# A change to a kernel

A Trainium2 kernel in Tile for eight cores. Each change is traced through the code before it is run; then its result is given, and at the end why.

## The inputs

From the reference program:

~~~python
D_MODEL = 1024
BATCH = 1
SEQ = 1024
DEPTH = 1
CTX_LEN = 256
GRID_W = 64
EPS = 1e-6
N_MOD = 6
A_WIDTH = D_MODEL
A_GROUPS = 8
A_GROUP_DIM = A_WIDTH // A_GROUPS
A_CHUNK = 128
B_HEADS = 4
B_DK = D_MODEL // 2 // B_HEADS
B_DV = D_MODEL // B_HEADS
B_QK_WIDTH = B_HEADS * B_DK
B_V_WIDTH = B_HEADS * B_DV
GATE_RANK = 16
GATE_TEMP = 16.0
GLA_CHUNK = 64
D_FF = ((8 * D_MODEL // 3 + 255) // 256) * 256
IN_SIZES = (A_WIDTH, A_WIDTH, B_QK_WIDTH, B_QK_WIDTH, B_V_WIDTH, B_V_WIDTH,
            GATE_RANK, GATE_RANK, D_MODEL, D_MODEL)
kernel_name = "hybrid_gmlp_gla_diffusion_block"
_first_inputs = setup_float32
_narrow_inputs = setup_float32
~~~

The reference program's inputs, by name, type and shape, before any split over the cores:

~~~text
x: bfloat16 [1, 1024, 1024]
c: bfloat16 [1, 1024]
ctx: bfloat16 [1, 256, 1024]
c_ctx: bfloat16 [1024]
w_ada: bfloat16 [1, 1024, 6144]
b_ada: bfloat16 [1, 6144]
norm1_g: bfloat16 [1, 1024]
w_in: bfloat16 [1, 1024, 7200]
ln_v_g: bfloat16 [1, 1024]
ln_v_b: bfloat16 [1, 1024]
w_spatial: bfloat16 [1, 8, 128, 128]
b_spatial: bfloat16 [1, 8, 128]
w_alpha_f: bfloat16 [1, 16, 512]
b_alpha_f: bfloat16 [1, 512]
w_alpha_b: bfloat16 [1, 16, 512]
b_alpha_b: bfloat16 [1, 512]
gla_norm_g: bfloat16 [1, 1024]
w_branch_a: bfloat16 [1, 1024, 1024]
w_branch_b: bfloat16 [1, 1024, 1024]
w_out: bfloat16 [1, 1024, 1024]
norm2_g: bfloat16 [1, 1024]
w_ffn_in: bfloat16 [1, 1024, 5632]
w_ffn_out: bfloat16 [1, 2816, 1024]
final_norm_g: bfloat16 [1024]
~~~

## The kernel

This version passes the check below. Parts that the changes do not touch are left out, as marked.

~~~python
from contextlib import ExitStack
from concourse import mybir
import concourse.bass as bass
BF = mybir.dt.bfloat16
F32 = mybir.dt.float32
AF = mybir.ActivationFunctionType
ALU = mybir.AluOpType
AX = mybir.AxisListType
ALL8 = ("core_a", "core_b", "hbm")
GROUPS = [list(range(8))]
EPS = 1e-6
N_LAT = 8
N_BLK = 10
def input_shard_spec():
    heads = ("core_a", "core_b")
    return {
        "x": (None, ALL8, None),
        "ctx": (None, ALL8, None),
        "c": (None, ALL8),
        "c_ctx": (ALL8,),
        "w_ada": (None, ALL8, None),
        "ln_v_g": (None, ALL8),
# ... lines 23 to 31 left out
def kernel(tc, ins, outs):
    nc = tc.nc
    pid = nc.sync.partition_id()
    with (
# ... lines 36 to 38 left out
        tc.tile_pool(name="psum", bufs=1, space=bass.MemoryType.PSUM) as pp,
        tc.manual_schedule(engines={mybir.EngineType.PE, mybir.EngineType.SP, mybir.EngineType.Activation}),
        ExitStack() as stack,
        ExitStack() as stackb,
    ):
        wp = stack.enter_context(tc.sbuf_pool(name="phase1", bufs=1, reuse_waits="tile"))
        bp = stackb.enter_context(tc.sbuf_pool(name="phase1b", bufs=1, reuse_waits="tile"))
        def mm_ps(name="mm", dt=F32, shape=(128, 512)):
            return pp.tile(list(shape), dt, name=name, tag="mm", bufs=3)
        xt = cp.tile([128, 1024], BF, name="xt")
        ct = wp.tile([32, 1024], BF, name="ct", tag="qT")
        cc = cp.tile([128, 2], BF, name="cc")
        wada = bp.tile([128, 2048], BF, name="wada", tag="hck")
        wada2 = wp.tile([128, 4096], BF, name="wada2", tag="t8")
        vec = cp.tile([128, 128], BF, name="vec")
        walpha = cp.tile([33, 256], BF, name="walpha")
# ... lines 55 to 59 left out
        nc.vector.memset(vec[:], 0.0)
        nc.gpsimd.memset(walpha[:], 0.0)
        def rows(at, n, ap):
            nc.sync.dma_start(out=vec[at:at + n, :], in_=ap)
        rows(0, 8, ins["norm1_g"][0].rearrange("(a b) -> a b", b=128))
        rows(8, 48, ins["b_ada"][0].rearrange("(a b) -> a b", b=128))
        wina = bp.tile([128, 8, 32], BF, name="wina")
        winv = bp.tile([128, 8, 384], BF, name="winv")
        winq = bp.tile([128, 8, 640], BF, name="winq")
# ... lines 69 to 72 left out
        nc.sync.dma_start(out=walpha[0:16, 0:128], in_=ins["w_alpha_f"][0])
        nc.sync.dma_start(out=walpha[16:32, 128:256], in_=ins["w_alpha_b"][0])
        nc.sync.dma_start(out=walpha[32:33, 0:128], in_=ins["b_alpha_f"][:, :])
        nc.sync.dma_start(out=walpha[32:33, 128:256], in_=ins["b_alpha_b"][:, :])
        nc.sync.dma_start(out=winv[:, :, 128:256], in_=wv[:, :, bass.ds(ow + 3072, 128)])
        nc.sync.dma_start(out=winv[:, :, 256:384], in_=wv[:, :, bass.ds(hd + 2560, 128)])
        lngb = cp.tile([128, 2, 128], BF, name="lngb")
        wsp = cp.tile([128, 128], BF, name="wsp")
        bsp = cp.tile([1, 4, 128], BF, name="bsp")
        wbig = {}
        fgb = cp.tile([128, 1024], BF, name="fgb")
# ... lines 84 to 87 left out
        def load_wfi(pool, after=None):
            j = len(wfi)
            n = fsizes[j]
            t = pool.tile([128, 8, 2, n * 128], BF, name=f"wfi{j}", tag=f"wfi{j % 5}")
            if after is not None:
                nc.gpsimd.tensor_copy(t[0:1, 0, 0, 0:1], after)
            for two in range(2):
                for h in range(2):
                    nc.sync.dma_start(out=t[:, 4 * h:4 * h + 4, two, :],
                                      in_=si[:, 4 * h:4 * h + 4, two, 512 * j:512 * j + n * 128])
            wfi.append(t)
        def load_wfo():
            j = len(wfo)
            n = (8, 8, 6)[j]
            t = hp.tile([128, n, 1024], BF, name=f"wfo{j}", tag=("w_branch_a", "w_branch_b", "w_out")[j])
            for h in range(n // 2):
                nc.sync.dma_start(out=t[:, 2 * h:2 * h + 2, :], in_=so[:, 8 * j + 2 * h:8 * j + 2 * h + 2, :])
            wfo.append(t)
        def gated_loads(after):
            nc.gpsimd.tensor_copy(winv[0:1, 0, 0:1], after)
            nc.sync.dma_start(out=winv[:, :, 0:128], in_=wv[:, :, bass.ds(ow + 1024, 128)])
            for at, col in ((0, hd + 2048), (256, ow + 4096), (128, ow), (384, ow + 5152), (512, ow + 6176)):
                nc.sync.dma_start(out=winq[:, :, at:at + 128], in_=wv[:, :, bass.ds(col, 128)])
            nc.sync.dma_start(out=wada2[:], in_=ins["w_ada"][0][:, 2048:6144])
            nc.sync.dma_start(out=vec[56:64, :], in_=ins["norm2_g"][0].rearrange("(a b) -> a b", b=128))
            nc.sync.dma_start(out=vec[74:75, :], in_=ins["gla_norm_g"][:, :])
            nc.sync.dma_start(out=lngb[:, 0, :], in_=ins["ln_v_g"][0].partition_broadcast(128))
            nc.sync.dma_start(out=lngb[:, 1, :], in_=ins["ln_v_b"][0].partition_broadcast(128))
            nc.sync.dma_start(out=wsp[:], in_=ins["w_spatial"][0, 0])
            for i in range(4):
                nc.sync.dma_start(out=bsp[:, i, :], in_=ins["b_spatial"][0])
            for nm in ("w_branch_a", "w_branch_b", "w_out"):
                t = hp.tile([128, 8, 1024], BF, name=nm, tag=nm)
                src = ins[nm][0].rearrange("(k p) f -> p k f", p=128)
                for h in range(4):
                    nc.sync.dma_start(out=t[:, 2 * h:2 * h + 2, :], in_=src[:, 2 * h:2 * h + 2, :])
                wbig[nm] = t
            nc.sync.dma_start(out=fgb[:], in_=ins["final_norm_g"][:].partition_broadcast(128))
            load_wfi(hp)
        ident = cp.tile([128, 128], BF, name="ident")
        ones = cp.tile([128, 128], BF, name="ones")
        masks = cp.tile([128, 2, 128], BF, name="masks")
        mcum = cp.tile([128, 2, 128], BF, name="mcum")
        msuf = cp.tile([128, 2, 128], BF, name="msuf")
        mtot = cp.tile([128, 3], BF, name="mtot")
        nhalf = cp.tile([128, 8], F32, name="nhalf")
        ssx = cp.tile([128, 2], F32, name="ssx")
# ... lines 135 to 143 left out
        nc.vector.tensor_scalar(msuf[:], masks[:], -1.0, 1.0, op0=ALU.mult, op1=ALU.add)
# ... lines 145 to 149 left out
        nc.vector.memset(mtot[0:64, 2:3], 0.0)
        def powm(out, in_, scale):
            nc.vector.tensor_scalar(out, in_, scale, EPS, op0=ALU.mult, op1=ALU.add)
            nc.gpsimd.tensor_tensor(out, out, nhalf[0:out.shape[0], 0:out.shape[1]], ALU.pow)
        afab = wp.tile([33, 1280], BF, name="afab")
        attm = [wp.tile([128, 8, 128], BF, name=f"attm{d}") for d in range(2)]
        scr = wp.tile([128, 1024], BF, name="scr", tag="e0")
        sil = cp.tile([128, 2], BF, name="sil")
        thc = cp.tile([128, 2], F32, name="thc")
        nc.scalar.activation(thc[:], cc[:], AF.Tanh, scale=0.5)
        nc.gpsimd.tensor_scalar(thc[:], thc[:], 0.5, 0.5, op0=ALU.mult, op1=ALU.add)
        nc.gpsimd.tensor_tensor(sil[:], thc[:], cc[:], ALU.mult)
        nc.scalar.activation(scr[:], xt[:], AF.Square, accum_out=ssx[:, 0:1])
        nc.scalar.activation(scr[0:32, :], ct[:], AF.Square, accum_out=ssx[0:32, 1:2])
        rsx = cp.tile([128, 2], F32, name="rsx")
        powm(rsx[:, 0:1], ssx[:, 0:1], 1.0 / 1024)
        powm(rsx[0:32, 1:2], ssx[0:32, 1:2], 1.0 / 1024)
        xn = wp.tile([128, 1024], BF, name="xn", tag="e1")
        cn = wp.tile([32, 1024], BF, name="cn", tag="e2")
# ... lines 169 to 173 left out
        ada1 = cp.tile([128, 32], F32, name="ada1")
        nc.vector.tensor_copy(ada1[:], psa[:, 0:32])
        psc = pp.tile([128, 8, 128], BF, name="psc", tag="tp", bufs=1)
        for k in range(8):
            nc.tensor.transpose(psc[:, k, 0:32], cn[:, k * 128:(k + 1) * 128], ident[0:32, 0:32])
        hcm = cp.tile([128, 8, 32], BF, name="hcm")
        nc.vector.tensor_copy(hcm[:], psc[:, :, 0:32])
        psx = pp.tile([128, 8, 128], BF, name="psx", tag="mm", bufs=3)
        for k in range(8):
            nc.tensor.transpose(psx[:, k, :], xn[:, k * 128:(k + 1) * 128], ident[:])
        hlm = wp.tile([128, 1024], BF, name="hlm", tag="e3")
        p2 = psx[:].rearrange("p k t -> p (k t)")
        nc.vector.tensor_copy(hlm[:, 0:512], p2[:, 0:512])
        nc.scalar.activation(hlm[:, 512:1024], p2[:, 512:1024], AF.Copy)
        ada1g = cp.tile([128, 8, 32], F32, name="ada1g")
        hc = bp.tile([128, 8, 256], BF, name="hc")
        hl = bp.tile([128, 8, 1024], BF, name="hl")
        with tc.collective(replica_groups=GROUPS, shared_outs=[ada1g[:], hc[:], hl[:]], sems=3) as cl:
# ... lines 192 to 194 left out
            n2 = cl.remote_dma_broadcast_einops(hl[:], hlm[:], remote_sem=cl.sems[2], repeat="R p f -> S p R f")
            cl.wait_inc(cl.sems[0], n0, acquire=[ada1g[:]])
            cl.wait_inc(cl.sems[1], n1, acquire=[hc[:]])
            cl.wait_inc(cl.sems[2], n2, acquire=[hl[:]])
        vecT = cp.tile([128, 128], F32, name="vecT")
        psv = pp.tile([128, 128], BF, name="psv", tag="mm", bufs=3)
        nc.tensor.transpose(psv[:, 0:64], vec[0:64, :], ident[0:64, 0:64])
        nc.vector.tensor_copy(vecT[:, 0:56], psv[:, 0:56])
        nc.gpsimd.memset(afab[32:33, :], 1.0)
        am = cp.tile([128, 16, 2], F32, name="am")
        nc.vector.tensor_reduce(am[:].rearrange("p a b -> p (a b)"), ada1g[:].rearrange("p r f -> p f r"), AX.X, ALU.add)
        gs1 = cp.tile([128, 2, 8], F32, name="gs1")
        sh1 = cp.tile([128, 2, 8], F32, name="sh1")
# ... lines 208 to 211 left out
        hck = bp.tile([128, 8, 256], BF, name="hck", tag="hck")
# ... lines 213 to 221 left out
        def modulate(n):
            for k in range(8):
                o = hl4[:, 4 * n:4 * n + 4, k, :]
                if k in (2, 5):
                    nc.scalar.activation(o, o, AF.Identity, scale=gs1[:, 0, k:k + 1], bias=sh1[:, 0, k:k + 1])
                elif k == 7:
                    nc.gpsimd.tensor_scalar(o, o, gs1[:, 0, k:k + 1], sh1[:, 0, k:k + 1], op0=ALU.mult, op1=ALU.add)
                else:
                    nc.vector.tensor_scalar(o, o, gs1[:, 0, k:k + 1], sh1[:, 0, k:k + 1], op0=ALU.mult, op1=ALU.add)
        for d in range(2):
            nc.gpsimd.memset(attm[d][:], 0.0)
        def proj(w, m, n):
            ps = mm_ps()
            o3 = ps[0:m, :].rearrange("p (r t) -> p r t", r=4)
            for k in range(8):
                nc.tensor.matmul(o3, w[:, k, :], hl4[:, 4 * n:4 * n + 4, k, :], start=(k == 0), stop=(k == 7))
            return ps[0:m, :]
        la = wp.tile([128, N_BLK, 2, 128], BF, name="la")
        vk = wp.tile([128, 2, 256], BF, name="vk")
        vt = wp.tile([128, 8, 256], BF, name="vt")
        kT = wp.tile([128, 1024], BF, name="kT")
        qT = wp.tile([128, 1024], BF, name="qT", tag="qT")
        def zbank(b0):
            ps = pp.tile([128, 512], F32, name="z", tag="kk", bufs=2)
            for i in range(2):
                nc.tensor.matmul(ps[:, i * 256:(i + 1) * 256], afab[:, (b0 + i) * 128:(b0 + i + 1) * 128], walpha[:],
                                 start=True, stop=True)
            nc.scalar.activation(la[:, b0:b0 + 2, :, :].rearrange("p a b c -> p (a b c)"), ps[:], AF.Softplus, scale=-1.0)
        ps = mm_ps()
# ... lines 251 to 253 left out
        ps = mm_ps()
# ... lines 255 to 259 left out
        zbank(0)
        modulate(0)
        modulate(1)
        for n in range(2):
# ... lines 264 to 266 left out
            for i in range(2):
                zbank(2 + 4 * n + 2 * i)
        def proj_v(p):
            ps = mm_ps()
            for r2 in range(2):
                for k in range(8):
                    nc.tensor.matmul(ps[:, r2 * 256:(r2 + 1) * 256], hl4[:, 2 * p + r2, k, :], winv[:, k, 0:256],
                                     start=(k == 0), stop=(k == 7))
            nc.vector.tensor_copy(vt[:, 2 * p:2 * p + 2, :].rearrange("p a b -> p (a b)"), ps[:])
        def vnat(b):
            return vk[:, b, 0:128] if b < 2 else vt[:, b - 2, 128:256]
        proj_v(0)
        tot = pp.tile([128, 2, N_BLK, 2], F32, name="tot", tag="tp", bufs=1)
# ... lines 280 to 282 left out
        ee = cp.tile([128, 2, N_BLK, 2], F32, name="ee")
        nc.scalar.activation(ee[:], tot[:], AF.Exp, scale=-1.0 / 16)
        kst = [wp.tile([128, N_BLK, 128], BF, name=f"kst{d}") for d in range(2)]
        kk = wp.tile([128, 8, 128], BF, name="kk")
        def k_state(b0, bn):
            for d in range(2):
                ps = mm_ps()
                o = ps[:, 0:bn * 128].rearrange("p (b c) -> p b c", b=bn)
                nc.tensor.matmul(o, msuf[:, d, :], la[:, b0:b0 + bn, d, :], start=True, stop=True)
                nc.scalar.activation(kst[d][:, b0:b0 + bn, :], o, AF.Exp, scale=-1.0 / 16)
                src = vk[:, :, 128:256] if b0 == 0 else kk[:, b0 - 2:b0 - 2 + bn, :]
                nc.vector.tensor_tensor(kst[d][:, b0:b0 + bn, :], kst[d][:, b0:b0 + bn, :], src, ALU.mult)
        k_state(0, 2)
        proj_v(1)
        ps = pp.tile([128, 8, 128], BF, name="pst", tag="tp", bufs=1)
# ... lines 298 to 303 left out
        sall = [wp.tile([128, 8, 128], BF, name=f"sall{d}") for d in range(2)]
        tprev = [None, None]
        order = [list(range(10)), [1, 0] + list(range(9, 1, -1))]
        def gla_step(s):
            ps = pp.tile([128, 2, 128], F32, name="kk", tag="kk", bufs=2)
            for d in range(2):
                b = order[d][s]
                if s < 9:
                    nc.tensor.matmul(ps[:, d, :], kst[d][:, b, :], vnat(b), start=True, stop=True)
                if s >= 2:
                    mid = ee[:, d, b, d:d + 1]
                    if d == 0:
                        nc.scalar.activation(sall[d][:, b - 2, :], tprev[d][:], AF.Copy, scale=mid)
                    else:
                        nc.gpsimd.tensor_scalar(sall[d][:, b - 2, :], tprev[d][:], mid, None, op0=ALU.mult)
                if s == 9:
                    continue
                t = rp.tile([128, 128], F32, name=f"T{d}", bufs=3)
                if s == 0:
                    nc.vector.tensor_copy(t[:], ps[:, d, :])
                else:
                    nc.vector.scalar_tensor_tensor(t[:], tprev[d][:], ee[:, d, b, 1 - d:2 - d], ps[:, d, :],
                                                   op0=ALU.mult, op1=ALU.add)
                tprev[d] = t
        qdec = [wp.tile([128, 1024], BF, name=f"qdec{d}", tag=f"e{d}") for d in range(2)]
        kinv = [wp.tile([128, 1024], BF, name=f"kinv{d}", tag=f"e{2 + d}") for d in range(2)]
        def decays(g):
            sl = slice(g * 512, (g + 1) * 512)
            for d in range(2):
                ps = mm_ps()
                for b in range(4):
                    nc.tensor.matmul(ps[:, b * 128:(b + 1) * 128], la[:, 2 + 4 * g + b, d, :], mcum[:, d, :],
                                     start=True, stop=True)
                nc.scalar.activation(qdec[d][:, sl], ps[:], AF.Exp, scale=-1.0 / 16)
                nc.scalar.activation(kinv[d][:, sl], ps[:], AF.Exp, scale=1.0 / 16)
                nc.vector.tensor_tensor(kinv[d][:, sl], kinv[d][:, sl], kT[:, sl], ALU.mult)
        def proj_q(n):
            sl = slice(n * 512, (n + 1) * 512)
            nc.vector.tensor_scalar(qT[:, sl], proj(winq[:, :, 0:128], 128, n), 128.0 ** -0.5, None, op0=ALU.mult)
            for d in range(2):
                nc.vector.tensor_tensor(qdec[d][:, sl], qdec[d][:, sl], qT[:, sl], ALU.mult)
# ... lines 345 to 351 left out
        gv = wp.tile([128, 8, 128], BF, name="gv")
        nc.scalar.activation(gv[:], vt[:, :, 0:128], AF.Gelu)
        bst = cp.tile([128, 8, 6], F32, name="bst")
        for r in range(8):
            nc.vector.bn_stats(bst[:, r, :], gv[:, r, :])
        bstg = cp.tile([128, 8, 48], F32, name="bstg")
        with tc.collective(replica_groups=GROUPS, shared_outs=[bstg[:]], sems=1) as cl:
            n = cl.remote_dma_broadcast_einops(bstg[:], bst[:].rearrange("p a b -> p (a b)"), remote_sem=cl.sems[0],
                                               repeat="R p f -> S p R f")
            cl.wait_inc(cl.sems[0], n, acquire=[bstg[:]])
        proj_q(1)
        gla_step(3)
        def gla_att(d, g):
            ps = mm_ps()
            p3 = ps[:].rearrange("p (a b) -> p a b", a=4)
            h0, h1 = (slice(0, 64), slice(64, 128)) if d == 0 else (slice(64, 128), slice(0, 64))
            for b in range(4):
                bl = 4 * g + b
                kb = kinv[d][:, bl * 128:(bl + 1) * 128]
                qb = qdec[d][:, bl * 128:(bl + 1) * 128]
                nc.tensor.matmul(p3[h0, b, h0], kb[:, h0], qb[:, h0], start=True, stop=True)
                nc.tensor.matmul(p3[:, b, h1], kb, qb[:, h1], start=True, stop=True)
            gl = slice(4 * g, 4 * g + 4)
            for hp_, hf in ((h0, h0), (slice(0, 128), h1)):
                nc.vector.tensor_tensor(attm[d][hp_, gl, hf], p3[hp_, :, hf],
                                        masks[hp_, d:d + 1, hf].to_broadcast([hp_.stop - hp_.start, 4, 64]), ALU.mult)
# ... lines 378 to 381 left out
        ada2 = cp.tile([128, 32], F32, name="ada2")
        nc.vector.tensor_copy(ada2[:], psa[:, 0:32])
        ada2g = cp.tile([128, 8, 32], F32, name="ada2g")
        late = wp.tile([128, 4, 1024], BF, name="late", tag="t8")
        uT, sr, th = late[:, 0, :], late[:, 1, :], late[:, 2, :]
        a2g = [wp.tile([128, 8, 128], BF, name=f"a2g{i}") for i in range(2)]
        a2a = wp.tile([128, 8, 128], BF, name="a2a")
        braw = wp.tile([128, 1024], BF, name="braw")
        psv = pp.tile([128, 128], BF, name="psv2", tag="tp", bufs=1)
        nc.tensor.transpose(psv[:], vec[:], ident[:])
        nc.vector.tensor_copy(vecT[:, 56:76], psv[:, 56:76])
        nc.vector.tensor_scalar(vecT[:, 74:75], vecT[:, 74:75], 0.5, None, op0=ALU.mult)
        def proj_r(n):
            ps = proj(winq[:, :, 256:384], 128, n)
            sl = slice(n * 512, (n + 1) * 512)
            nc.scalar.activation(th[:, sl], ps, AF.Tanh, scale=0.5)
            nc.vector.scalar_tensor_tensor(sr[:, sl], th[:, sl], 1.0, ps, op0=ALU.add, op1=ALU.mult)
        def proj_u(n):
            nc.scalar.activation(uT[:, n * 512:(n + 1) * 512], proj(winq[:, :, 128:256], 128, n), AF.Gelu)
        def proj_g(gi, n):
            ps = proj(winq[:, :, 384 + gi * 128:512 + gi * 128], 128, n)
            tg = rp.tile([128, 512], BF, name="tg")
            nc.scalar.activation(tg[:], ps, AF.Tanh, scale=0.5)
            nc.vector.tensor_scalar(a2g[gi][:, 4 * n:4 * n + 4, :], tg[:].rearrange("p (r t) -> p r t", r=4),
                                    0.5, 0.5, op0=ALU.mult, op1=ALU.add)
        osq = th
        def gla_o(g):
            po = pp.tile([128, 512], F32, name="po", tag="o", bufs=2)
# ... lines 410 to 440 left out
        ps = mm_ps()
        for s in range(8):
            nc.tensor.matmul(ps[:, s:s + 1], osq[:, s * 128:(s + 1) * 128], ones[:, 0:1], start=True, stop=True)
        sso = cp.tile([128, 8], F32, name="sso")
        nc.vector.tensor_copy(sso[:], ps[:, 0:8])
        proj_g(0, 0)
        pst = pp.tile([128, 8, 128], BF, name="pst2", tag="tp", bufs=1)
        nc.tensor.transpose(pst[:, 0, :], wsp[:], ident[:])
        wspT = cp.tile([128, 128], BF, name="wspT")
        nc.vector.tensor_copy(wspT[:], pst[:, 0, :])
        mv = cp.tile([128, 8, 2], F32, name="mv")
# ... lines 452 to 454 left out
        rsv = cp.tile([128, 8], F32, name="rsv")
        powm(rsv[:], mv[:, :, 1], 1.0)
# ... lines 457 to 471 left out
        ad = hp.tile([128, 8, 128], BF, name="ad")
        bd = hp.tile([128, 8, 128], BF, name="bd")
        gd = [hp.tile([128, 8, 128], BF, name=f"gd{i}") for i in range(2)]
        ssd = cp.tile([128, 8, 1], F32, name="ssd")
# ... lines 476 to 478 left out
        with tc.collective(replica_groups=GROUPS, shared_outs=[ada2g[:], ad[:], bd[:], ssd[:], gd[0][:], gd[1][:]],
                           sems=6) as cl:
            waits = []
            a2a_pat = "R P S F -> S P R F"
            n = cl.remote_dma_broadcast_einops(ssd[:], sso[:].unsqueeze(2), remote_sem=cl.sems[0], rearrange=a2a_pat)
            waits.append((cl.sems[0], n, ssd))
            n = cl.remote_dma_broadcast_einops(bd[:], braw[:].rearrange("p (s t) -> p s t", s=8),
                                               remote_sem=cl.sems[1], rearrange=a2a_pat)
            waits.append((cl.sems[1], n, bd))
            n = cl.remote_dma_broadcast_einops(ada2g[:], ada2[:], remote_sem=cl.sems[2], repeat="R p f -> S p R f")
            waits.append((cl.sems[2], n, ada2g))
            n = cl.remote_dma_broadcast_einops(ad[:], a2a[:], remote_sem=cl.sems[3], rearrange=a2a_pat)
            waits.append((cl.sems[3], n, ad))
            for i in range(2):
                n = cl.remote_dma_broadcast_einops(gd[i][:], a2g[i][:], remote_sem=cl.sems[4 + i], rearrange=a2a_pat)
                waits.append((cl.sems[4 + i], n, gd[i]))
            for sem, n, t in waits:
                cl.wait_inc(sem, n, acquire=[t[:]])
        stackb.close()
        stack.close()
        p2 = stack.enter_context(tc.sbuf_pool(name="phase2", bufs=1, reuse_waits="tile"))
        wp = p2
        rso = cp.tile([128, 4], F32, name="rso")
        s3 = ssd[:].rearrange("p (h two) o -> p h (two o)", two=2)
        nc.vector.tensor_tensor(rso[:].unsqueeze(2), s3[:, :, 0:1], s3[:, :, 1:2], ALU.add)
        powm(rso[:], rso[:], 1.0 / 256)
        diag = wp.tile([128, 4, 128], BF, name="diag")
# ... lines 506 to 510 left out
        bT = wp.tile([128, 8, 128], BF, name="bT", tag="m0")
# ... lines 512 to 514 left out
        am2 = cp.tile([128, 32], F32, name="am2")
        nc.vector.tensor_reduce(am2[:], ada2g[:].rearrange("p r f -> p f r"), AX.X, ALU.add)
        nc.vector.tensor_tensor(am2[:], am2[:], vecT[:, 24:56], ALU.add)
        gs2 = cp.tile([128, 8], F32, name="gs2")
        nc.vector.scalar_tensor_tensor(gs2[:], am2[:, 16:24], 1.0, vecT[:, 56:64], op0=ALU.add, op1=ALU.mult)
        yT = wp.tile([128, 8, 128], BF, name="yT")
        ty = wp.tile([128, 8, 128], BF, name="ty", tag="m1")
        def branch(w, src, gate, out, g):
            ps = mm_ps()
            for m in range(4):
                mc = slice((4 * g + m) * 128, (4 * g + m + 1) * 128)
                for k in range(8):
                    nc.tensor.matmul(ps[:, m * 128:(m + 1) * 128], w[:, k, mc], src[:, k, :],
                                     start=(k == 0), stop=(k == 7))
            gl = slice(4 * g, 4 * g + 4)
            nc.vector.tensor_tensor(out[:, gl, :], ps[:].rearrange("p (m t) -> p m t", m=4), gate[:, gl, :], ALU.mult)
        load_wfi(p2, after=gd[1][0:1, 0, 0:1])
# ... lines 532 to 535 left out
        load_wfi(p2)
        load_wfo()
# ... lines 538 to 541 left out
        load_wfo()
        gb = [wp.tile([128, 1024], BF, name=f"gb{i}") for i in range(2)]
        for i in range(2):
            for h in range(2):
                dg = p2.tile([128, 4, 128], BF, name="dg", bufs=2)
                for m in range(4):
                    c = 24 * i + 4 * h + m
                    nc.gpsimd.tensor_scalar(dg[:, m, :], ident[:], am2[:, c:c + 1], None, op0=ALU.mult)
                ps = mm_ps()
                nc.tensor.matmul(ps[:], ones[:], dg[:].rearrange("p a b -> p (a b)"), start=True, stop=True)
                nc.scalar.activation(gb[i][:, h * 512:(h + 1) * 512], ps[:], AF.Copy)
        x1 = wp.tile([128, 1024], F32, name="x1")
        scr2 = wp.tile([128, 512], BF, name="scr2")
        ss2 = cp.tile([128, 4], F32, name="ss2")
        nc.vector.memset(ss2[:], 0.0)
        def residual(out, ps, sl, gate, res, name):
            t = p2.tile([128, 512], F32, name="tres", bufs=2)
            w = sl.stop - sl.start
            nc.vector.tensor_tensor(t[:, 0:w], ps, gate[:, sl], ALU.mult)
            nc.vector.tensor_tensor(out[:, sl], t[:, 0:w], res[:, sl], ALU.add)
        for i, (c0, c1) in enumerate(((0, 512), (512, 768), (768, 1024))):
            sl = slice(c0, c1)
            po = pp.tile([128, 512], F32, name="po2", tag="o", bufs=2)
# ... lines 565 to 568 left out
        r2 = cp.tile([128, 1], F32, name="r2")
        nc.vector.tensor_reduce(r2[:], ss2[:, 0:3], AX.X, ALU.add)
        powm(r2[:], r2[:], 1.0 / 1024)
        xn2 = wp.tile([128, 1024], BF, name="xn2", tag="m1")
        nc.vector.tensor_scalar(xn2[:, 0:512], x1[:, 0:512], r2[:, 0:1], None, op0=ALU.mult)
        nc.scalar.activation(xn2[:, 512:1024], x1[:, 512:1024], AF.Copy, scale=r2[:, 0:1])
        h2 = wp.tile([128, 8, 128], BF, name="h2", tag="m0")
        for k in range(8):
            if k % 2 == 0:
                ps = pp.tile([128, 2, 128], BF, name="psh", tag="mm", bufs=3)
            nc.tensor.transpose(ps[:, k % 2, :], xn2[:, k * 128:(k + 1) * 128], ident[:])
            if k % 2 == 0:
                nc.vector.tensor_scalar(h2[:, k, :], ps[:, 0, :], gs2[:, k:k + 1], am2[:, 8 + k:9 + k],
                                        op0=ALU.mult, op1=ALU.add)
            else:
                nc.scalar.activation(h2[:, k, :], ps[:, 1, :], AF.Identity, scale=gs2[:, k:k + 1],
                                     bias=am2[:, 8 + k:9 + k])
        mid = wp.tile([128, 22, 128], BF, name="mid")
        for j in range(6):
            n = fsizes[j]
            pg = mm_ps()
            pa = pp.tile([128, 512], F32, name="pa", tag="o", bufs=2)
# ... lines 591 to 595 left out
            if j == 0:
                load_wfo()
                load_wfi(hp)
            sg = p2.tile([128, 512], BF, name="sg", bufs=2)
# ... lines 600 to 603 left out
        xo = wp.tile([128, 1024], BF, name="xo")
        ss3 = cp.tile([128, 4], F32, name="ss3")
        nc.vector.memset(ss3[:], 0.0)
        parts = ((0, 512), (512, 768), (768, 1024))
        allo = p2.tile([128, 8, 1024], BF, name="allo", tag="wfi1")
        pall = p2.tile([128, 8192], BF, name="pall", tag="wfi2")
        pieces = [pall[:, 8 * c0:8 * c1].rearrange("p (r c) -> p r c", r=8) for c0, c1 in parts]
        r3 = cp.tile([128, 1], F32, name="r3")
        r3g = cp.tile([128, 8, 1], F32, name="r3g")
        for i, (c0, c1) in enumerate(parts):
            sl = slice(c0, c1)
            po = pp.tile([128, 512], F32, name="acc", tag="kk", bufs=2)
# ... lines 616 to 622 left out
        with tc.collective(replica_groups=GROUPS, shared_outs=pieces + [r3g[:]], sems=4) as cl:
# ... lines 624 to 640 left out
~~~

## The check

Each version is built for the chip and then run in the instruction-level simulator with its race detector on. The run must end, and the outputs must be finite and agree with the reference within bounds. A version can fail by a data race, a semaphore race, a deadlock, NaN or inf, wrong values, a read of memory that it has not written, or a refusal by the build. The simulator fills memory that was never written with NaN and refuses most reads of bytes that still belong to an earlier tile. Tile gives a tile its slot at its first write; tiles of one tag take their slots in the order in which the code first writes them, while other ready work may be reordered; a deadlock over slots is found when the kernel is built. The race detector takes semaphore waits and drains, with what follows from them, as order. Queue order serves between TensorE's matmuls and transposes, except in the row-tile case below; on another engine it does not order a compute instruction's write after an earlier compute instruction's read, whatever the distance. It also counts as data races, when nothing orders them, two engines on one PSUM bank and 32-partition quadrant, reads included; two matmuls from different row tiles of one tiling mode into one bank and quadrant; and two Pool instructions in which different Q7 cores both read or both write the same 16 partitions, the cores being counted from each operand's start partition. A wait on an engine's compute instruction covers its earlier compute instructions. Most reads of SBUF or PSUM bytes last written under another tensor's name are refused, padding included.

## Change 1, to the kernel above

~~~diff
--- before.py
+++ after.py
@@ -37,7 +37,8 @@
         tc.sbuf_pool(name="rot", bufs=2) as rp,
         tc.sbuf_pool(name="shared", bufs=1) as hp,
         tc.tile_pool(name="psum", bufs=1, space=bass.MemoryType.PSUM) as pp,
-        tc.manual_schedule(engines={mybir.EngineType.PE, mybir.EngineType.SP, mybir.EngineType.Activation}),
+        tc.manual_schedule(engines={mybir.EngineType.PE, mybir.EngineType.SP, mybir.EngineType.Activation,
+                                    mybir.EngineType.Pool}),
         ExitStack() as stack,
         ExitStack() as stackb,
     ):
@@ -57,12 +58,8 @@
         nc.scalar.dma_start(out=cc[:, 1:2], in_=ins["c_ctx"][:].unsqueeze(1))
         nc.sync.dma_start(out=wada[:], in_=ins["w_ada"][0][:, 0:2048])
         nc.scalar.dma_start(out=ct[:], in_=ins["ctx"][0])
+        nc.vector.memset(walpha[:], 0.0)
         nc.vector.memset(vec[:], 0.0)
-        nc.gpsimd.memset(walpha[:], 0.0)
-        def rows(at, n, ap):
-            nc.sync.dma_start(out=vec[at:at + n, :], in_=ap)
-        rows(0, 8, ins["norm1_g"][0].rearrange("(a b) -> a b", b=128))
-        rows(8, 48, ins["b_ada"][0].rearrange("(a b) -> a b", b=128))
         wina = bp.tile([128, 8, 32], BF, name="wina")
         winv = bp.tile([128, 8, 384], BF, name="winv")
         winq = bp.tile([128, 8, 640], BF, name="winq")
@@ -70,12 +67,10 @@
         hd = (pid // 2) * 128
         ow = pid * 128
         nc.sync.dma_start(out=wina[:], in_=wv[:, :, 5120:5152])
-        nc.sync.dma_start(out=walpha[0:16, 0:128], in_=ins["w_alpha_f"][0])
-        nc.sync.dma_start(out=walpha[16:32, 128:256], in_=ins["w_alpha_b"][0])
-        nc.sync.dma_start(out=walpha[32:33, 0:128], in_=ins["b_alpha_f"][:, :])
-        nc.sync.dma_start(out=walpha[32:33, 128:256], in_=ins["b_alpha_b"][:, :])
         nc.sync.dma_start(out=winv[:, :, 128:256], in_=wv[:, :, bass.ds(ow + 3072, 128)])
         nc.sync.dma_start(out=winv[:, :, 256:384], in_=wv[:, :, bass.ds(hd + 2560, 128)])
+        nc.sync.dma_start(out=vec[0:8, :], in_=ins["norm1_g"][0].rearrange("(a b) -> a b", b=128))
+        nc.sync.dma_start(out=vec[8:56, :], in_=ins["b_ada"][0].rearrange("(a b) -> a b", b=128))
         lngb = cp.tile([128, 2, 128], BF, name="lngb")
         wsp = cp.tile([128, 128], BF, name="wsp")
         bsp = cp.tile([1, 4, 128], BF, name="bsp")
@@ -122,7 +117,7 @@
                 for h in range(4):
                     nc.sync.dma_start(out=t[:, 2 * h:2 * h + 2, :], in_=src[:, 2 * h:2 * h + 2, :])
                 wbig[nm] = t
-            nc.sync.dma_start(out=fgb[:], in_=ins["final_norm_g"][:].partition_broadcast(128))
+            load_wfi(hp)
             load_wfi(hp)
         ident = cp.tile([128, 128], BF, name="ident")
         ones = cp.tile([128, 128], BF, name="ones")
@@ -141,6 +136,10 @@
                                 fill=0.0, base=0, channel_multiplier=-1)
         nc.gpsimd.affine_select(out=masks[:, 1, :], in_=ones[:], pattern=[[-1, 128]], compare_op=ALU.is_ge,
                                 fill=0.0, base=0, channel_multiplier=1)
+        nc.gpsimd.dma_start(out=walpha[0:16, 0:128], in_=ins["w_alpha_f"][0])
+        nc.gpsimd.dma_start(out=walpha[16:32, 128:256], in_=ins["w_alpha_b"][0])
+        nc.gpsimd.dma_start(out=walpha[32:33, 0:128], in_=ins["b_alpha_f"][:, :])
+        nc.gpsimd.dma_start(out=walpha[32:33, 128:256], in_=ins["b_alpha_b"][:, :])
         nc.vector.tensor_scalar(msuf[:], masks[:], -1.0, 1.0, op0=ALU.mult, op1=ALU.add)
         nc.vector.tensor_copy(mcum[:], masks[:])
         nc.vector.tensor_scalar(mcum[0:64, 0, :], masks[0:64, 0, :], 1.0, None, op0=ALU.subtract)
@@ -151,14 +150,28 @@
         def powm(out, in_, scale):
             nc.vector.tensor_scalar(out, in_, scale, EPS, op0=ALU.mult, op1=ALU.add)
             nc.gpsimd.tensor_tensor(out, out, nhalf[0:out.shape[0], 0:out.shape[1]], ALU.pow)
+        def rsq(out, in_, scale):
+            n = in_.shape[1]
+            v = cp.tile([128, 8], F32, name="rsq_v", bufs=2)
+            y = cp.tile([128, 8], F32, name="rsq_y", bufs=2)
+            a = cp.tile([128, 8], F32, name="rsq_a", bufs=2)
+            v, y, a = v[:, 0:n], y[:, 0:n], a[:, 0:n]
+            nc.vector.tensor_scalar(v, in_, scale, EPS, op0=ALU.mult, op1=ALU.add)
+            nc.vector.tensor_scalar(y.bitcast(mybir.dt.int32), v.bitcast(mybir.dt.int32), -0.5, 1597463007.0,
+                                    op0=ALU.mult, op1=ALU.add)
+            nc.vector.tensor_scalar(v, v, -0.5, None, op0=ALU.mult)
+            for it in range(3):
+                nc.vector.tensor_tensor(a, y, y, ALU.mult)
+                nc.vector.tensor_tensor(a, a, v, ALU.mult)
+                nc.vector.scalar_tensor_tensor(out if it == 2 else y, a, 1.5, y, op0=ALU.add, op1=ALU.mult)
         afab = wp.tile([33, 1280], BF, name="afab")
         attm = [wp.tile([128, 8, 128], BF, name=f"attm{d}") for d in range(2)]
         scr = wp.tile([128, 1024], BF, name="scr", tag="e0")
         sil = cp.tile([128, 2], BF, name="sil")
         thc = cp.tile([128, 2], F32, name="thc")
         nc.scalar.activation(thc[:], cc[:], AF.Tanh, scale=0.5)
-        nc.gpsimd.tensor_scalar(thc[:], thc[:], 0.5, 0.5, op0=ALU.mult, op1=ALU.add)
-        nc.gpsimd.tensor_tensor(sil[:], thc[:], cc[:], ALU.mult)
+        nc.vector.tensor_scalar(thc[:], thc[:], 0.5, 0.5, op0=ALU.mult, op1=ALU.add)
+        nc.vector.tensor_tensor(sil[:], thc[:], cc[:], ALU.mult)
         nc.scalar.activation(scr[:], xt[:], AF.Square, accum_out=ssx[:, 0:1])
         nc.scalar.activation(scr[0:32, :], ct[:], AF.Square, accum_out=ssx[0:32, 1:2])
         rsx = cp.tile([128, 2], F32, name="rsx")
@@ -188,19 +201,23 @@
         ada1g = cp.tile([128, 8, 32], F32, name="ada1g")
         hc = bp.tile([128, 8, 256], BF, name="hc")
         hl = bp.tile([128, 8, 1024], BF, name="hl")
-        with tc.collective(replica_groups=GROUPS, shared_outs=[ada1g[:], hc[:], hl[:]], sems=3) as cl:
+        with tc.collective(replica_groups=GROUPS, shared_outs=[ada1g[:], hc[:], hl[:]], sems=4) as cl:
             n0 = cl.remote_dma_broadcast_einops(ada1g[:], ada1[:], remote_sem=cl.sems[0], repeat="R p f -> S p R f")
             n1 = cl.remote_dma_broadcast_einops(hc[:], hcm[:].rearrange("p k t -> p (k t)"), remote_sem=cl.sems[1],
                                                 repeat="R p f -> S p R f")
-            n2 = cl.remote_dma_broadcast_einops(hl[:], hlm[:], remote_sem=cl.sems[2], repeat="R p f -> S p R f")
+            n2 = cl.remote_dma_broadcast_einops(hl[:, :, 0:512], hlm[:, 0:512], remote_sem=cl.sems[2],
+                                                repeat="R p f -> S p R f")
+            n3 = cl.remote_dma_broadcast_einops(hl[:, :, 512:1024], hlm[:, 512:1024], remote_sem=cl.sems[3],
+                                                repeat="R p f -> S p R f")
             cl.wait_inc(cl.sems[0], n0, acquire=[ada1g[:]])
             cl.wait_inc(cl.sems[1], n1, acquire=[hc[:]])
-            cl.wait_inc(cl.sems[2], n2, acquire=[hl[:]])
+            cl.wait_inc(cl.sems[2], n2, acquire=[hl[:, :, 0:512]])
+            cl.wait_inc(cl.sems[3], n3, acquire=[hl[:, :, 512:1024]])
         vecT = cp.tile([128, 128], F32, name="vecT")
         psv = pp.tile([128, 128], BF, name="psv", tag="mm", bufs=3)
         nc.tensor.transpose(psv[:, 0:64], vec[0:64, :], ident[0:64, 0:64])
         nc.vector.tensor_copy(vecT[:, 0:56], psv[:, 0:56])
-        nc.gpsimd.memset(afab[32:33, :], 1.0)
+        nc.vector.memset(afab[32:33, :], 1.0)
         am = cp.tile([128, 16, 2], F32, name="am")
         nc.vector.tensor_reduce(am[:].rearrange("p a b -> p (a b)"), ada1g[:].rearrange("p r f -> p f r"), AX.X, ALU.add)
         gs1 = cp.tile([128, 2, 8], F32, name="gs1")
@@ -219,17 +236,15 @@
                 nc.vector.tensor_scalar(o, hcv[:, k], gs1[:, 1, k:k + 1], sh1[:, 1, k:k + 1], op0=ALU.mult, op1=ALU.add)
         hl4 = hl[:].rearrange("p r (k t) -> p r k t", k=8)
         gated_loads(gs1[0:1, 0, 0:1])
-        def modulate(n):
-            for k in range(8):
+        def modulate(n, ks):
+            for k in ks:
                 o = hl4[:, 4 * n:4 * n + 4, k, :]
-                if k in (2, 5):
+                if k % 4 == 2:
                     nc.scalar.activation(o, o, AF.Identity, scale=gs1[:, 0, k:k + 1], bias=sh1[:, 0, k:k + 1])
-                elif k == 7:
+                elif k % 4 == 3 and k > 3:
                     nc.gpsimd.tensor_scalar(o, o, gs1[:, 0, k:k + 1], sh1[:, 0, k:k + 1], op0=ALU.mult, op1=ALU.add)
                 else:
                     nc.vector.tensor_scalar(o, o, gs1[:, 0, k:k + 1], sh1[:, 0, k:k + 1], op0=ALU.mult, op1=ALU.add)
-        for d in range(2):
-            nc.gpsimd.memset(attm[d][:], 0.0)
         def proj(w, m, n):
             ps = mm_ps()
             o3 = ps[0:m, :].rearrange("p (r t) -> p r t", r=4)
@@ -257,9 +272,13 @@
                 nc.tensor.matmul(ps[:, b * 256:(b + 1) * 256], hck[:, k, b * 128:(b + 1) * 128], winv[:, k, 128:384],
                                  start=(k == 0), stop=(k == 7))
         nc.vector.tensor_copy(vk[:].rearrange("p a b -> p (a b)"), ps[:])
+        modulate(0, range(4))
+        modulate(1, range(4))
         zbank(0)
-        modulate(0)
-        modulate(1)
+        modulate(0, range(4, 8))
+        modulate(1, range(4, 8))
+        for d in range(2):
+            nc.gpsimd.memset(attm[d][:], 0.0)
         for n in range(2):
             nc.vector.tensor_copy(afab[0:32, 256 + n * 512:768 + n * 512], proj(wina, 32, n))
             ps = proj(winv[:, :, 256:384], 128, n)
@@ -306,10 +325,12 @@
         order = [list(range(10)), [1, 0] + list(range(9, 1, -1))]
         def gla_step(s):
             ps = pp.tile([128, 2, 128], F32, name="kk", tag="kk", bufs=2)
+            if s < 9:
+                for d in range(2):
+                    b = order[d][s]
+                    nc.tensor.matmul(ps[:, d, :], kst[d][:, b, :], vnat(b), start=True, stop=True)
             for d in range(2):
                 b = order[d][s]
-                if s < 9:
-                    nc.tensor.matmul(ps[:, d, :], kst[d][:, b, :], vnat(b), start=True, stop=True)
                 if s >= 2:
                     mid = ee[:, d, b, d:d + 1]
                     if d == 0:
@@ -354,11 +375,6 @@
         bst = cp.tile([128, 8, 6], F32, name="bst")
         for r in range(8):
             nc.vector.bn_stats(bst[:, r, :], gv[:, r, :])
-        bstg = cp.tile([128, 8, 48], F32, name="bstg")
-        with tc.collective(replica_groups=GROUPS, shared_outs=[bstg[:]], sems=1) as cl:
-            n = cl.remote_dma_broadcast_einops(bstg[:], bst[:].rearrange("p a b -> p (a b)"), remote_sem=cl.sems[0],
-                                               repeat="R p f -> S p R f")
-            cl.wait_inc(cl.sems[0], n, acquire=[bstg[:]])
         proj_q(1)
         gla_step(3)
         def gla_att(d, g):
@@ -382,6 +398,13 @@
         ada2 = cp.tile([128, 32], F32, name="ada2")
         nc.vector.tensor_copy(ada2[:], psa[:, 0:32])
         ada2g = cp.tile([128, 8, 32], F32, name="ada2g")
+        bstg = cp.tile([128, 8, 48], F32, name="bstg")
+        with tc.collective(replica_groups=GROUPS, shared_outs=[bstg[:], ada2g[:]], sems=2) as cl:
+            n = cl.remote_dma_broadcast_einops(bstg[:], bst[:].rearrange("p a b -> p (a b)"), remote_sem=cl.sems[0],
+                                               repeat="R p f -> S p R f")
+            n2 = cl.remote_dma_broadcast_einops(ada2g[:], ada2[:], remote_sem=cl.sems[1], repeat="R p f -> S p R f")
+            cl.wait_inc(cl.sems[0], n, acquire=[bstg[:]])
+            cl.wait_inc(cl.sems[1], n2, acquire=[ada2g[:]])
         late = wp.tile([128, 4, 1024], BF, name="late", tag="t8")
         uT, sr, th = late[:, 0, :], late[:, 1, :], late[:, 2, :]
         a2g = [wp.tile([128, 8, 128], BF, name=f"a2g{i}") for i in range(2)]
@@ -443,7 +466,33 @@
             nc.tensor.matmul(ps[:, s:s + 1], osq[:, s * 128:(s + 1) * 128], ones[:, 0:1], start=True, stop=True)
         sso = cp.tile([128, 8], F32, name="sso")
         nc.vector.tensor_copy(sso[:], ps[:, 0:8])
+        A2A = "R P S F -> S P R F"
+        ad = hp.tile([128, 8, 128], BF, name="ad")
+        bd = hp.tile([128, 8, 128], BF, name="bd")
+        gd = [hp.tile([128, 8, 128], BF, name=f"gd{i}") for i in range(2)]
+        ssd = cp.tile([128, 8, 1], F32, name="ssd")
+        with tc.collective(replica_groups=GROUPS, shared_outs=[bd[:], ssd[:]], sems=2) as cl:
+            n = cl.remote_dma_broadcast_einops(ssd[:], sso[:].unsqueeze(2), remote_sem=cl.sems[0], rearrange=A2A)
+            n2 = cl.remote_dma_broadcast_einops(bd[:], braw[:].rearrange("p (s t) -> p s t", s=8),
+                                                remote_sem=cl.sems[1], rearrange=A2A)
+            cl.wait_inc(cl.sems[0], n, acquire=[ssd[:]])
+            cl.wait_inc(cl.sems[1], n2, acquire=[bd[:]])
         proj_g(0, 0)
+        am2 = cp.tile([128, 32], F32, name="am2")
+        nc.vector.tensor_reduce(am2[:], ada2g[:].rearrange("p r f -> p f r"), AX.X, ALU.add)
+        nc.vector.tensor_tensor(am2[:], am2[:], vecT[:, 24:56], ALU.add)
+        gs2 = cp.tile([128, 8], F32, name="gs2")
+        nc.vector.scalar_tensor_tensor(gs2[:], am2[:, 16:24], 1.0, vecT[:, 56:64], op0=ALU.add, op1=ALU.mult)
+        gb = [cp.tile([128, 1024], BF, name=f"gb{i}") for i in range(2)]
+        for i in range(2):
+            for h in range(2):
+                dg = rp.tile([128, 4, 128], BF, name="dg")
+                for m in range(4):
+                    c = 24 * i + 4 * h + m
+                    nc.gpsimd.tensor_scalar(dg[:, m, :], ident[:], am2[:, c:c + 1], None, op0=ALU.mult)
+                ps = mm_ps()
+                nc.tensor.matmul(ps[:], ones[:], dg[:].rearrange("p a b -> p (a b)"), start=True, stop=True)
+                nc.scalar.activation(gb[i][:, h * 512:(h + 1) * 512], ps[:], AF.Copy)
         pst = pp.tile([128, 8, 128], BF, name="pst2", tag="tp", bufs=1)
         nc.tensor.transpose(pst[:, 0, :], wsp[:], ident[:])
         wspT = cp.tile([128, 128], BF, name="wspT")
@@ -453,7 +502,7 @@
         for r in range(8):
             nc.vector.bn_aggr(mv[:, r, :], b4[:, :, r, :])
         rsv = cp.tile([128, 8], F32, name="rsv")
-        powm(rsv[:], mv[:, :, 1], 1.0)
+        rsq(rsv[:], mv[:, :, 1], 1.0)
         vln = late[:, 3, :].rearrange("p (r c) -> p r c", r=8)
         for r in range(8):
             nc.vector.tensor_scalar(vln[:, r, :], gv[:, r, :], mv[:, r, 0:1], rsv[:, r:r + 1],
@@ -469,29 +518,16 @@
                                  start=False, stop=(b == 3), skip_group_check=True)
             nc.vector.tensor_tensor(a2a[:, 4 * g:4 * g + 4, :], ps[:].rearrange("p (r t) -> p r t", r=4),
                                     uT[:, g * 512:(g + 1) * 512].rearrange("p (r t) -> p r t", r=4), ALU.mult)
-        ad = hp.tile([128, 8, 128], BF, name="ad")
-        bd = hp.tile([128, 8, 128], BF, name="bd")
-        gd = [hp.tile([128, 8, 128], BF, name=f"gd{i}") for i in range(2)]
-        ssd = cp.tile([128, 8, 1], F32, name="ssd")
         proj_g(0, 1)
         proj_g(1, 0)
         proj_g(1, 1)
-        with tc.collective(replica_groups=GROUPS, shared_outs=[ada2g[:], ad[:], bd[:], ssd[:], gd[0][:], gd[1][:]],
-                           sems=6) as cl:
+        with tc.collective(replica_groups=GROUPS, shared_outs=[ad[:], gd[0][:], gd[1][:]], sems=3) as cl:
             waits = []
-            a2a_pat = "R P S F -> S P R F"
-            n = cl.remote_dma_broadcast_einops(ssd[:], sso[:].unsqueeze(2), remote_sem=cl.sems[0], rearrange=a2a_pat)
-            waits.append((cl.sems[0], n, ssd))
-            n = cl.remote_dma_broadcast_einops(bd[:], braw[:].rearrange("p (s t) -> p s t", s=8),
-                                               remote_sem=cl.sems[1], rearrange=a2a_pat)
-            waits.append((cl.sems[1], n, bd))
-            n = cl.remote_dma_broadcast_einops(ada2g[:], ada2[:], remote_sem=cl.sems[2], repeat="R p f -> S p R f")
-            waits.append((cl.sems[2], n, ada2g))
-            n = cl.remote_dma_broadcast_einops(ad[:], a2a[:], remote_sem=cl.sems[3], rearrange=a2a_pat)
-            waits.append((cl.sems[3], n, ad))
+            n = cl.remote_dma_broadcast_einops(ad[:], a2a[:], remote_sem=cl.sems[0], rearrange=A2A)
+            waits.append((cl.sems[0], n, ad))
             for i in range(2):
-                n = cl.remote_dma_broadcast_einops(gd[i][:], a2g[i][:], remote_sem=cl.sems[4 + i], rearrange=a2a_pat)
-                waits.append((cl.sems[4 + i], n, gd[i]))
+                n = cl.remote_dma_broadcast_einops(gd[i][:], a2g[i][:], remote_sem=cl.sems[1 + i], rearrange=A2A)
+                waits.append((cl.sems[1 + i], n, gd[i]))
             for sem, n, t in waits:
                 cl.wait_inc(sem, n, acquire=[t[:]])
         stackb.close()
@@ -501,7 +537,7 @@
         rso = cp.tile([128, 4], F32, name="rso")
         s3 = ssd[:].rearrange("p (h two) o -> p h (two o)", two=2)
         nc.vector.tensor_tensor(rso[:].unsqueeze(2), s3[:, :, 0:1], s3[:, :, 1:2], ALU.add)
-        powm(rso[:], rso[:], 1.0 / 256)
+        rsq(rso[:], rso[:], 1.0 / 256)
         diag = wp.tile([128, 4, 128], BF, name="diag")
         for h in range(4):
             nc.vector.tensor_scalar(diag[:, h, :], ident[:], rso[:, h:h + 1], None, op0=ALU.mult)
@@ -512,11 +548,6 @@
         nc.vector.tensor_tensor(bT[:].rearrange("p (h two) t -> p h two t", two=2),
                                 bd[:].rearrange("p (h two) t -> p h two t", two=2),
                                 psr4.unsqueeze(2).to_broadcast([128, 4, 2, 128]), ALU.mult)
-        am2 = cp.tile([128, 32], F32, name="am2")
-        nc.vector.tensor_reduce(am2[:], ada2g[:].rearrange("p r f -> p f r"), AX.X, ALU.add)
-        nc.vector.tensor_tensor(am2[:], am2[:], vecT[:, 24:56], ALU.add)
-        gs2 = cp.tile([128, 8], F32, name="gs2")
-        nc.vector.scalar_tensor_tensor(gs2[:], am2[:, 16:24], 1.0, vecT[:, 56:64], op0=ALU.add, op1=ALU.mult)
         yT = wp.tile([128, 8, 128], BF, name="yT")
         ty = wp.tile([128, 8, 128], BF, name="ty", tag="m1")
         def branch(w, src, gate, out, g):
@@ -533,23 +564,10 @@
             branch(wbig["w_branch_a"], ad, gd[0], yT, g)
         load_wfi(p2)
         load_wfi(p2)
-        load_wfi(p2)
-        load_wfo()
         for g in range(2):
             branch(wbig["w_branch_b"], bT, gd[1], ty, g)
             gl = slice(4 * g, 4 * g + 4)
             nc.vector.tensor_tensor(yT[:, gl, :], yT[:, gl, :], ty[:, gl, :], ALU.add)
-        load_wfo()
-        gb = [wp.tile([128, 1024], BF, name=f"gb{i}") for i in range(2)]
-        for i in range(2):
-            for h in range(2):
-                dg = p2.tile([128, 4, 128], BF, name="dg", bufs=2)
-                for m in range(4):
-                    c = 24 * i + 4 * h + m
-                    nc.gpsimd.tensor_scalar(dg[:, m, :], ident[:], am2[:, c:c + 1], None, op0=ALU.mult)
-                ps = mm_ps()
-                nc.tensor.matmul(ps[:], ones[:], dg[:].rearrange("p a b -> p (a b)"), start=True, stop=True)
-                nc.scalar.activation(gb[i][:, h * 512:(h + 1) * 512], ps[:], AF.Copy)
         x1 = wp.tile([128, 1024], F32, name="x1")
         scr2 = wp.tile([128, 512], BF, name="scr2")
         ss2 = cp.tile([128, 4], F32, name="ss2")
@@ -573,16 +591,15 @@
         nc.vector.tensor_scalar(xn2[:, 0:512], x1[:, 0:512], r2[:, 0:1], None, op0=ALU.mult)
         nc.scalar.activation(xn2[:, 512:1024], x1[:, 512:1024], AF.Copy, scale=r2[:, 0:1])
         h2 = wp.tile([128, 8, 128], BF, name="h2", tag="m0")
+        pst = [pp.tile([128, 4, 128], BF, name=f"psh{i}", tag="mm", bufs=3) for i in range(2)]
         for k in range(8):
-            if k % 2 == 0:
-                ps = pp.tile([128, 2, 128], BF, name="psh", tag="mm", bufs=3)
-            nc.tensor.transpose(ps[:, k % 2, :], xn2[:, k * 128:(k + 1) * 128], ident[:])
-            if k % 2 == 0:
-                nc.vector.tensor_scalar(h2[:, k, :], ps[:, 0, :], gs2[:, k:k + 1], am2[:, 8 + k:9 + k],
-                                        op0=ALU.mult, op1=ALU.add)
+            nc.tensor.transpose(pst[k // 4][:, k % 4, :], xn2[:, k * 128:(k + 1) * 128], ident[:])
+        for k in range(8):
+            ps = pst[k // 4][:, k % 4, :]
+            if k < 4:
+                nc.vector.tensor_scalar(h2[:, k, :], ps, gs2[:, k:k + 1], am2[:, 8 + k:9 + k], op0=ALU.mult, op1=ALU.add)
             else:
-                nc.scalar.activation(h2[:, k, :], ps[:, 1, :], AF.Identity, scale=gs2[:, k:k + 1],
-                                     bias=am2[:, 8 + k:9 + k])
+                nc.scalar.activation(h2[:, k, :], ps, AF.Identity, scale=gs2[:, k:k + 1], bias=am2[:, 8 + k:9 + k])
         mid = wp.tile([128, 22, 128], BF, name="mid")
         for j in range(6):
             n = fsizes[j]
@@ -594,8 +611,11 @@
                         nc.tensor.matmul(dst[:, f * 128:(f + 1) * 128], wfi[j][:, k, two, f * 128:(f + 1) * 128],
                                          h2[:, k, :], start=(k == 0), stop=(k == 7))
             if j == 0:
+                load_wfi(hp)
                 load_wfo()
-                load_wfi(hp)
+                load_wfo()
+                load_wfo()
+                nc.sync.dma_start(out=fgb[:], in_=ins["final_norm_g"][:].partition_broadcast(128))
             sg = p2.tile([128, 512], BF, name="sg", bufs=2)
             nc.scalar.activation(sg[:, 0:n * 128], pg[:, 0:n * 128], AF.Silu)
             nc.vector.tensor_tensor(mid[:, 4 * j:4 * j + n, :].rearrange("p a b -> p (a b)"), pa[:, 0:n * 128],
@@ -604,7 +624,7 @@
         xo = wp.tile([128, 1024], BF, name="xo")
         ss3 = cp.tile([128, 4], F32, name="ss3")
         nc.vector.memset(ss3[:], 0.0)
-        parts = ((0, 512), (512, 768), (768, 1024))
+        parts = ((0, 512), (512, 896), (896, 1024))
         allo = p2.tile([128, 8, 1024], BF, name="allo", tag="wfi1")
         pall = p2.tile([128, 8192], BF, name="pall", tag="wfi2")
         pieces = [pall[:, 8 * c0:8 * c1].rearrange("p (r c) -> p r c", r=8) for c0, c1 in parts]
~~~

### Trace

**Step 1. Hunks in order.**
- Pool joins `manual_schedule`.
- `walpha` is cleared on VectorE. Its four loads move to the Pool queue, and the `vec` loads move later.
- `gated_loads` loses `fgb` and gains a second `load_wfi(hp)`.
- `rsq` is added, with three `cp` tags at `bufs=2`; the `thc`/`sil` arithmetic goes to VectorE.
- The `hl` broadcast is split in two, sems 3 to 4; the `afab` memset goes to VectorE.
- `modulate(n, ks)` is split and the `attm` memsets move after it.
- `gla_step` issues both matmuls first.
- The `bstg` collective moves and takes `ada2g`.
- `bd`/`ssd` get an earlier collective; `am2`, `gs2`, `gb` and `dg` move into phase 1, with `gb` in `cp` and `dg` in `rp`.
- `rsq` replaces two `powm` calls; the last all-to-all shrinks to three semaphores.
- Phase 2 drops one `load_wfi(p2)` and two `load_wfo`; the `psh` tiles are reshaped; in the `j == 0` block come `load_wfi(hp)`, three `load_wfo` and `fgb`.
- `parts` becomes 512, 384 and 128 columns.

**Step 2. `walpha`.** Does a load precede the memset? `nc.vector.memset(walpha[:], 0.0)` comes first in the code, and the four `nc.gpsimd.dma_start` lines write the same tile afterwards. Tile tracks write-after-write, and `zbank`, the reader, comes much later. Rows 0:16, 16:32 and 32 are the same as before. Closed.

**Step 3. `rsq`.** For `rsv`, n = 8. `v` = var + EPS. `y` as int32 is -0.5·bits + 1597463007, the usual inverse-root seed. VectorE computes in fp32, so the low bits are rounded, which moves the seed by about 1e-5 relative. Then `v` becomes -0.5·v, and each trip gives a = y²·(-0.5v) and y·(a + 1.5), which is Newton's step. Three trips converge. With `rso`, `out` and `in_` are the same tile (n = 4). `in_` is read only in the first line and `out` is written only at `it == 2`, so the aliasing is harmless.

**Step 4. Split broadcast.** Do the halves cover `hl`? Columns 0:512 and 512:1024 use `cl.sems[2]` and `cl.sems[3]`, each with its own count and `acquire`. In `hlm` the two column halves are written by VectorE and ScalarE, so each send has one producer. Every byte of `hl` is acquired before `modulate`.

**Step 5. `modulate`.** `range(4)` and `range(4, 8)` cover k = 0..7 for each n. k = 2 and 6 go to ScalarE, 7 to Pool, the rest to VectorE. Each k is done once per n, all before `proj(wina, 32, n)`. The `attm` memsets precede `gla_att`, their writer.

**Step 6. `gla_step` and PSUM.** Two `start=True` matmuls go to disjoint columns of one bank. The second clears the first's written-bits, but neither accumulates further, so the data stand. By the Trainium skill's PSUM page only bits are cleared. PSUM tags remain mm 3, tp 1, kk 2 and o 2, which is 8 banks. The `psh` tiles are 1 KiB each in separate banks: `pst[0]` is read by VectorE, `pst[1]` by ScalarE. No bank is shared by the two readers.

**Step 7. Moved reads.** `am2` reads `ada2g`, now acquired in the `bstg` collective, and `vecT[:, 24:56]`, written from `psv`. `gs2` reads `vecT[:, 56:64]`, written from `psv2` before `proj_r` is defined. Both writers precede. `dg` takes Pool writes, then the PE matmul into `mm_ps()`, then a ScalarE copy, all consistent in program order. No cycle is visible with Pool in order: its `dg` work waits on VectorE and an earlier collective only.

**Step 8. FFN weights.** `wfi` order: j = 0 and 1 in `hp`; j = 2 (the `after=` one), 3 and 4 in `p2`; j = 5 in `hp` under tag `wfi0`, loaded after the j = 0 matmuls have been traced. The three `load_wfo` take tags of the branch weights, whose readers precede. `fgb` is now written in that block; its reader is in the left-out tail, after the loop or later. Six `wfi` entries exist by j = 5. Closed on order.

**Step 9. Does it still fit?** `load_wfi` gives `[128, 8, 2, 512]` bf16 for j = 1: 16,384 bytes per partition. Tag `wfi1` was in `p2`, which opens only after `stack.close()`; now it is in `hp`, which is open beside phase 1 and phase 1b. `gb` (4,096) and `dg` (2 × 1,024) also move beside phase 1. The total must be formed from printed tiles, in bytes per partition.

- `hp`: three branch weights 49,152; `wfi0` and `wfi1` 32,768; `ad`, `bd`, two `gd` 8,192. Sum 90,112.
- `phase1`: `qT` 2,048; `t8` 8,192; `afab` 2,560; `attm` 4,096; `e0`–`e3` 8,192; `la` 5,120; `vk` 1,024; `vt` 4,096; `kT` 2,048; `kst` 5,120; `kk` 2,048; `sall` 4,096; `gv` 2,048; `a2g` 4,096; `a2a` 2,048; `braw` 2,048. Sum 58,880.
- `phase1b`: tag `hck` 4,096; `wina` 512; `winv` 6,144; `winq` 10,240; `hc` 4,096; `hl` 16,384. Sum 41,472.
- `rot`: `T0`, `T1` at three buffers 3,072; `tg` 2,048; `dg` 2,048. Sum 7,168.
- `cp`: `xt` 2,048, `fgb` 2,048, `gb` 4,096, `bstg` 1,536, `ada1g`, `ada2g` and `bsp` 1,024 each, and the small tiles about 6,400. Sum about 19,200.

Total about 216,800 bytes, or 211.7 KiB, before padding and before any tile in the left-out lines.

**Step 10. The limit.** The Trainium skill's SBUF page gives 224 KiB active per partition on trn2, less 16 KiB of DMA-descriptor scratch, so about 208 KiB (212,992 bytes) usable. The sum exceeds it by about 3,800 bytes. Could late slots rescue it? `fgb` is first written in phase 2; without it and the tiny phase-2 tiles of `cp` about 214,500 remain, still above. Left-out tiles only add.

The passing code, by the same sum, is 16,384 + 4,096 + 2,048 + 192 less: about 194,100 bytes, which fits, so the count agrees with the earlier build. The kernel shares memory by explicit tags, and `phase1` and `phase1b` close only after the last all-to-all, so nothing printed frees room sooner.

**Step 11. Phase 2.** `p2` holds `wfi2`–`wfi4` 49,152, `allo` 16,384 in its own slot now, and about 26,100 more. With `cp`, `rot` and `hp` that is about 208,100, under the limit but near it. The binding point is phase 1.

**Step 12. Forecast.** No ordering or value fault was found. The one finding is met at build time on every schedule: the second `load_wfi(hp)` in `gated_loads`, with `gb` and `dg`, takes phase 1 past the usable partition. The margin is small, and rests on the 16 KiB scratch being reserved. The forecast is that the build refuses for lack of SBUF space.

Verdict before the run: the build refuses it (chance of passing: 27 in 100).

### Result

The version was refused by the build.

~~~text
ValueError: Not enough space for pool "phase1b" with 40.5 kb per partition, max_allocated=0 in MemoryType.SB. There was 36.34375 kb per partition left
Pool allocated at kernel.py:53
~~~

## Trying a fix

Steps 9 and 10 found this. Their 41,472 bytes for phase1b are the message's 40.5 kb. With 36.34375 kb left, 4.15625 kb, or 4,256 bytes, are missing. Three tiles need no separate phase-1 bytes: `fgb` can live in phase 2, `dg` can share `tg`'s slots, and `hcm` can share `e0`.

~~~diff
--- before.py
+++ after.py
@@ -76,5 +76,4 @@
         bsp = cp.tile([1, 4, 128], BF, name="bsp")
         wbig = {}
-        fgb = cp.tile([128, 1024], BF, name="fgb")
         fsizes = [4, 4, 4, 4, 4, 2]
         wfi, wfo = [], []
@@ -190,5 +189,5 @@
         for k in range(8):
             nc.tensor.transpose(psc[:, k, 0:32], cn[:, k * 128:(k + 1) * 128], ident[0:32, 0:32])
-        hcm = cp.tile([128, 8, 32], BF, name="hcm")
+        hcm = wp.tile([128, 8, 32], BF, name="hcm", tag="e0")
         nc.vector.tensor_copy(hcm[:], psc[:, :, 0:32])
         psx = pp.tile([128, 8, 128], BF, name="psx", tag="mm", bufs=3)
@@ -424,5 +423,5 @@
         def proj_g(gi, n):
             ps = proj(winq[:, :, 384 + gi * 128:512 + gi * 128], 128, n)
-            tg = rp.tile([128, 512], BF, name="tg")
+            tg = rp.tile([128, 512], BF, name="tg", tag="tg")
             nc.scalar.activation(tg[:], ps, AF.Tanh, scale=0.5)
             nc.vector.tensor_scalar(a2g[gi][:, 4 * n:4 * n + 4, :], tg[:].rearrange("p (r t) -> p r t", r=4),
@@ -487,5 +486,5 @@
         for i in range(2):
             for h in range(2):
-                dg = rp.tile([128, 4, 128], BF, name="dg")
+                dg = rp.tile([128, 4, 128], BF, name="dg", tag="tg")
                 for m in range(4):
                     c = 24 * i + 4 * h + m
@@ -616,4 +615,5 @@
                 load_wfo()
                 load_wfo()
+                fgb = p2.tile([128, 1024], BF, name="fgb")
                 nc.sync.dma_start(out=fgb[:], in_=ins["final_norm_g"][:].partition_broadcast(128))
             sg = p2.tile([128, 512], BF, name="sg", bufs=2)
~~~

The patch saves 2,048 bytes for `fgb`, 2,048 for `dg` and 512 for `hcm`: 4,608 against 4,256 missing. Phase 2 then needs about 93,700 printed bytes of about 100,700. Slot order is `scr`, `hcm`, `qdec0` and `tg`, `dg`, `tg`, with no visible cycle. The margin of 352 bytes is thin but counted from the message; the larger risk is a fault of the change that the refused build hid. Chance of passing: 77 in 100.

The patched version passed the check.

The pass shows that at least the 4,256 missing bytes were saved, and that the check finds no second fault behind the refusal; the version was not run on a chip. The patch cures the fault for the check. It gives up some freedom: `dg` and `tg` now rotate through two slots, and `hcm` waits for `scr`. By the count, moving the second `load_wfi(hp)` back to `p2` would also free enough, at the cost of that early load; it was not run.

## Why change 1 failed

The rule comes from the message: a pool is reserved in one piece beside every pool still open, however late its tiles or theirs are first written.

Before the change `wfi1`, `gb` and `dg` sat in `p2`, opened only after `stackb.close()` and `stack.close()`. With them there and `rsq` absent, 22,720 bytes more were free, and `phase1b` had 18,464 to spare.

On a chip. The build refuses this version, so no program exists and nothing reaches a chip.

The trace in hindsight. Right outcome, by the real cause. Steps 9 and 10 decided it: the second `load_wfi(hp)`, `gb` and `dg` were added up beside `phase1` and `phase1b`. The overrun of "about 3,800 bytes" was close to the true one.

One clause is false, though the refusal does not turn on it. Step 7 says that Pool's `dg` work waits "on VectorE and an earlier collective only", but four `dg` tiles share two slots of `rot`, so the third and fourth also wait for the TensorE matmuls that read the first two.

Two parts rested on an estimate: the "about 6,400" for small `cp` tiles, and the 208 KiB limit. With that limit the message implies about 19,600 bytes for `cp`, against "about 19,200". The refusal answers whether a late first write such as `fgb`'s could rescue the build: it did not; moving that tile to `p2`, with the two shared slots, did. Step 11's phase-2 sum was not tested on the refused version; the patched version, with `fgb` added to `p2`, did fit.

To carry over. When a change prefetches weights or builds tiles earlier by moving them into a pool that outlives the phase, add up in bytes every pool open at once in the earlier phase, since a slot that was free later may not exist there.
